# A change to a kernel

A Trainium2 kernel in Tile. Each change is traced through the code before it is run; then its result is given, and at the end why.

## The inputs

From the reference program:

~~~python
D_MODEL = 1024
BATCH = 1
SEQ = 2048
DEPTH = 1
MEM_LEN = 256
RMS_EPS = 1e-6
RW_HEADS = 8
RW_HEAD_DIM = 64
RW_WIDTH = RW_HEADS * RW_HEAD_DIM
DECAY_LORA = 64
AAA_LORA = 64
LNX_EPS = 64e-5
L2_EPS = 1e-12
SW_HEADS = 8
SW_KV_HEADS = 2
SW_GROUP = SW_HEADS // SW_KV_HEADS
SW_HEAD_DIM = 64
SW_WIDTH = SW_HEADS * SW_HEAD_DIM
SW_KV_WIDTH = SW_KV_HEADS * SW_HEAD_DIM
WINDOW = 128
BLOCK = 128
ROPE_THETA = 10000.0
NEG_INF = -1e30
X_HEADS = 4
X_HEAD_DIM = 128
X_WIDTH = X_HEADS * X_HEAD_DIM
N_BRANCHES = 3
IN_SPLITS = (RW_WIDTH, RW_WIDTH, RW_WIDTH, DECAY_LORA, AAA_LORA, RW_WIDTH,
             SW_WIDTH, SW_KV_WIDTH, SW_KV_WIDTH, SW_WIDTH,
             X_WIDTH, X_WIDTH,
             N_BRANCHES * D_MODEL)
IN_WIDTH = sum(IN_SPLITS)
kernel_name = 'hybrid_rwkv7_swa_sink_memxattn_gated'
~~~

The reference program's inputs, by name, type and shape:

~~~text
x: float32 [1, 2048, 1024]
mem: float32 [1, 256, 1024]
positions: int32 [1, 2048]
norm_g: float32 [1, 1024]
mem_norm_g: float32 [1, 1024]
w_in: float32 [1, 1024, 7552]
mu_rkv: float32 [1, 3, 512]
mu_wa: float32 [1, 2, 64]
w0: float32 [1, 512]
w2: float32 [1, 64, 512]
a0: float32 [1, 512]
a2: float32 [1, 64, 512]
k_k: float32 [1, 512]
k_a: float32 [1, 512]
r_k: float32 [1, 8, 64]
lnx_g: float32 [1, 512]
lnx_b: float32 [1, 512]
q_norm_g: float32 [1, 64]
k_norm_g: float32 [1, 64]
sinks: float32 [1, 8]
xq_norm_g: float32 [1, 128]
xk_norm_g: float32 [1, 128]
w_mem_kv: float32 [1, 1024, 1024]
w_proj_a: float32 [1, 512, 1024]
w_proj_b: float32 [1, 512, 1024]
w_proj_c: float32 [1, 512, 1024]
w_out: float32 [1, 1024, 1024]
~~~

## The kernel

This version passes the check below. Parts that the changes do not touch are left out, as marked.

~~~python
import math
from contextlib import ExitStack
import numpy as np
import concourse.bass as bass
import concourse.tile as tile
from concourse import mybir
F32 = mybir.dt.float32
F32R = mybir.dt.float32r
BF16 = mybir.dt.bfloat16
I32 = mybir.dt.int32
AF = mybir.ActivationFunctionType
ALU = mybir.AluOpType
AX = mybir.AxisListType
PSUM = bass.MemoryType.PSUM
T, D, M = 2048, 1024, 256
TB = 512
NG = 12
NRT = 6
PASSES = 4
RING = 10
C = 64
NC_ = TB // C
EPS = 1e-6
DEC = 0.5 * math.exp(-0.5)
B_R, B_K, B_V, B_WA, B_ZA, B_Q, B_SK, B_SV, B_ZB, B_XQ, B_ZC, B_G = 0, 4, 8, 12, 13, 17, 21, 22, 23, 27, 31, 35
PV = {}
# ... lines 27 to 32 left out
NPV = _n
LAT = {"PE": 200, "DVE": 45, "ACT": 35, "POOL": 80, "SP": 30}
NAMES = {mybir.EngineType.PE: "PE", mybir.EngineType.DVE: "DVE", mybir.EngineType.Activation: "ACT",
         mybir.EngineType.Pool: "POOL", mybir.EngineType.SP: "SP"}
class Step:
    def __init__(self, ins, masks):
        self.ins, self.eng = ins, NAMES[ins.engine]
        self.reads, self.writes = ([self.region(a.bass_ap, masks) for a in aps if getattr(a, "bass_ap", None) is not None]
                                   for aps in (ins.ins, ins.outs))
        self.reads, self.writes = ([r for r in l if r] for l in (self.reads, self.writes))
        self.before, self.after, self.opens, self.end, self.held = set(), [], [], None, set()
        self.bytes = 512 * self.n((self.writes + self.reads)[0]) if self.is_dma() else 0
        getattr(self, "cost_" + ("SP" if self.bytes else self.eng))()
    def is_dma(self):
        return isinstance(self.ins, mybir.InstDMA)
    @staticmethod
    def region(ap, masks):
        t, dims = ap.tensor, tuple(tuple(d) for d in ap.ap)
        if not hasattr(t, "source_name"):
            return None
        if t._space != bass.MemoryType.SB:
            return t.name, 1, 1, dims, t._space == PSUM, ap.dtype
        row = math.prod(list(t.shape)[1:])
        key = dims, ap.offset, row
        if key not in masks:
            p, f = divmod(ap.offset, row)
            m = 1 << f
# ... lines 60 to 62 left out
            masks[key] = sum(1 << q for q in range(p // 32, (p + dims[0][1] - 1) // 32 + 1)), m
        return (t.name, *masks[key], dims, False, ap.dtype)
    def n(self, r):
        return math.prod(d[1] for d in r[3][1:])
# ... lines 67 to 80 left out
    def cost_ACT(self):
        r = self.reads[0]
        self.dur = (170 if r[4] else 206) + 0.83 * self.n(r) + 90 * max(0, len(self.reads) - 1)
        if self.ins.func == AF.Sin:
            self.dur += 1300
        self.busy = self.dur - 85
    def cost_DVE(self):
        r, two = self.reads[0] if self.reads else self.writes[0], sum(self.n(x) > 1 for x in self.reads) > 1
        slow = two or r[4] or type(self.ins).__name__ not in ("InstTensorScalarPtr", "InstTensorCopy", "InstMemset")
        self.dur = 155 + (1.05 if slow else 0.53) * self.n(r) + 30 * (len(self.reads) - 1)
        if getattr(self.ins, "is_tensor_tensor_scan", False):
            self.dur = 150 + 2.1 * self.n(r)
        self.busy = max(60, self.dur - 85)
    def cost_POOL(self):
        n = self.n(self.writes[0])
        two = len(self.reads) > 1
        self.dur = (1300 if n > 256 else 900 if n > 64 else 450 + 150 * n) if two else 180 + 0.8 * n
        self.busy = self.dur + 80
    def cost_SP(self):
        self.dur, self.busy = 2200, 420
def steps(instructions, manual, ahead=1000):
# ... lines 102 to 129 left out
    def __init__(self, bufs):
        self.free, self.queue = [None] * bufs, []
# ... lines 132 to 149 left out
    orders = {e: [] for e in clock}
    missing = {s: len(s.before) for s in todo}
    def seen_by(s, b):
        if b.eng == s.eng:
            return 0 if s.eng == "PE" else b.end + 30
        return b.end + LAT[s.eng]
    def room(s):
        at, s.held = 0.0, set()
        for name in s.opens:
            t = tags[source[name]]
            if t.queue[heads[source[name]]] != name or not t.free:
                return None
            old = t.free[0]
            if old:
                at = max([at] + [seen_by(s, b) for b in last[old].values()])
                s.held = s.held | set(last[old].values())
        return at
    def offer(s):
        at = room(s)
        if at is None:
            parked.add(s)
            ready[s.eng].pop(s, None)
        else:
            parked.discard(s)
            ready[s.eng][s] = max([at] + [seen_by(s, b) for b in s.before])
# ... lines 175 to 179 left out
    for _ in todo:
# ... lines 181 to 186 left out
        at, e = best
# ... lines 188 to 249 left out
def order(tc, manual):
    todo = steps(list(tc.nc.cur_bb.bb.instructions), manual)
    tries = []
    for _ in range(PASSES):
        orders = lay_out(tc, todo)
        tries.append((max(s.end for l in orders.values() for s in l), len(tries), orders))
# ... lines 256 to 258 left out
    orders = min(tries, key=lambda t: t[:2])[2]
    how = mybir.DependencyInfo(mybir.DependencyClass.NoSync, mybir.DependencyReason.DATA)
    for l in orders.values():
        for a, b in zip(l, l[1:]):
            tc.add_manual_dep(b.ins, a.ins.name, how, reason="order")
def build(tc, A, nsb=4):
    nc = tc.nc
    es = ExitStack()
    V, S, G, PE = nc.vector, nc.scalar, nc.gpsimd, nc.tensor
    def pool(name, bufs, **kw):
        return es.enter_context(tc.tile_pool(name=name, bufs=bufs, **kw))
    fp = pool("fp", 1)
    hp = pool("hp", 1)
    wp = pool("wp", RING)
    rp = pool("rp", 1)
# ... lines 274 to 277 left out
    cp = pool("cp", 1)
    xp = pool("xp", 1)
    def g2(dt=F32, shape=(128, TB)):
        return gp_.tile(list(shape), dt, name="g2")
    ps = pool("ps", 1, space=PSUM)
    def mm_ps():
        return ps.tile([128, 512], F32, name="mm", bufs=2)
    def rw_ps():
        return ps.tile([128, 512], F32, name="rw", bufs=2)
    def s_ps():
        return ps.tile([128, 512], F32, name="as_", bufs=2)
    def o_ps():
        return ps.tile([128, 512], F32, name="oo", bufs=1)
    manual = {}
    def behind(later, earlier, done=False):
        manual.setdefault(later.ins.name, []).append(earlier.ins.name)
        tc.add_manual_dep(later.ins, earlier.ins.name, mybir.DependencyInfo(
            mybir.DependencyClass.Sync if done else mybir.DependencyClass.NoSync, mybir.DependencyReason.DATA), reason="order")
    def const(name, shape, src=None):
        t = (bp if name == "ident" else fp if name == "eye32" else cp).tile(shape, F32, name="c_" + name)
        nc.sync.dma_start(t, A[name] if src is None else src)
        return t
# ... lines 300 to 304 left out
    ident = const("ident", [128, 128])
    pv = const("pv", [128, NPV])
    x0 = []
    for h in (0, 2):
        x0.append([])
        for i in (h, h + 1):
            x0[-1].append([])
            for u in range(2):
                xt = g2() if h else rp.tile([128, TB], F32, name="rt", bufs=NRT)
# ... lines 314 to 319 left out
    gmask = cp.tile([128, 128], BF16, name="gmask")
    amask = bp.tile([128, 256], BF16, name="amask")
    def pcol(name, i=0):
        o, w = PV[name]
        return pv[:, o + i:o + i + 1]
    def pcols(name):
        o, w = PV[name]
        return pv[:, o:o + w]
    dv = fp.tile([128, 64], F32, name="dv")
    DV = {}
    def derive(name, w):
        o = sum(x[1] for x in DV.values())
        DV[name] = (o, w)
        return dv[:, o:o + w]
    def dcol(name, i=0):
        return dv[:, DV[name][0] + i:DV[name][0] + i + 1]
    for nm in ("mu_r", "mu_k", "mu_v", "mu_wa"):
# ... lines 337 to 342 left out
    smask = bp.tile([128, TB], BF16, name="smask")
    G.memset(smask, 1.0)
    G.memset(smask.rearrange("p (c t) -> p c t", t=C)[:, :, 0], 0.0)
    mhalf = cp.tile([128, 32], F32, name="mhalf")
    G.memset(mhalf, -0.5)
    def rpow(out, in_, add, scale=1.0):
        if scale == 1.0:
            G.tensor_scalar(out, in_, add, None, op0=ALU.add)
        else:
            G.tensor_scalar(out, in_, scale, add, op0=ALU.mult, op1=ALU.add)
        n = out.shape[-1]
        G.tensor_tensor(out, out, mhalf[:, :n], op=ALU.pow)
    dp = pool("dp", 1, space=bass.MemoryType.DRAM)
    kept = {}
    def wblock(src, key=None):
        w = wp.tile([128, 2, 512], F32R, name="whl")
# ... lines 359 to 361 left out
        raw = wp.tile([128, 512], F32, name="whl")
# ... lines 363 to 365 left out
        if key is not None and nsb > 1:
            kept[key] = dp.tile([128, 2, 512], F32, name=f"k{len(kept)}")
            nc.sync.dma_start(kept[key], w.bitcast(F32))
        return w[:, 0], w[:, 1]
    def wtiles(src, k, key=None):
        for b in range(2):
            hi, lo = (t.rearrange("p (k c) -> p k c", k=k // 2) for t in wblock(src[:, b * 512:(b + 1) * 512], key and key + (b,)))
            for j in range(k // 2):
                yield hi[:, j], lo[:, j]
    def gemm3(out, pairs):
        n = len(pairs)
        for i, ((lh, ll), (rh, rl)) in enumerate(pairs):
            PE.matmul(out, lh, rh, start=i == 0, stop=False)
            PE.matmul(out, lh, rl, start=False, stop=False)
            PE.matmul(out, ll, rh, start=False, stop=i == n - 1)
    def norm_T(src_rows, ntile, g, hi, lo, ahead=None):
        ss = xp.tile([128, 4, 2], F32, name="ss", bufs=2)
        rs = xp.tile([128, 4], F32, name="rs", bufs=2)
        def load(h):
            xs = []
            for i in (h, h + 1):
                xs.append([tmp(), tmp()])
                for u in range(2):
                    nc.scalar.dma_start(xs[-1][u], src_rows(i)[:, u * 512:(u + 1) * 512])
            return xs
        for h in range(0, ntile, 2):
            xs = ahead[h // 2] if ahead else load(h)
            for i, xt in zip((h, h + 1), xs):
                for u in range(2):
                    sq = rp.tile([128, 512], BF16, name="ibc", bufs=2)
# ... lines 396 to 414 left out
    def proj(blk, hT, n=TB):
        o = mm_ps()
        gemm3(o[:, :n], [(w, (hT[0][:, k, :n], hT[1][:, k, :n])) for k, w in enumerate(wtiles(A["w_in"][blk], 8, ("in", blk)))])
        return o
    def tok_stat(sq, nh, ntile, out):
        rhs = bones if nh == 2 else ones1
        for i in range(ntile):
            PE.matmul(out[:, i * nh:(i + 1) * nh], sq[:, i * 128:(i + 1) * 128], rhs, start=True, stop=True)
    bones2 = cp.tile([128, 128], F32R, name="bones2")
    V.tensor_copy(bones2.rearrange("p (a b) -> p a b", b=64), bones.unsqueeze(2).to_broadcast([128, 2, 64]))
    ones1 = cp.tile([128, 1], F32, name="ones1")
    V.memset(ones1, 1.0)
    def bcast_T(out, st, nh, ntile):
        w = 128 // nh
        rep = tmp()[:, :ntile * 128]
        V.tensor_copy(rep.rearrange("p (a b) -> p a b", b=w), st[:, :ntile * nh].unsqueeze(2).to_broadcast([128, ntile * nh, w]))
        for i in range(ntile):
            PE.transpose(out[:, i * 128:(i + 1) * 128], rep[:, i * 128:(i + 1) * 128], ident)
    cosT = bp.tile([128, TB], F32, name="cosT")
    sinT = bp.tile([128, TB], F32, name="sinT")
    def rope_tables(b):
        TWO_PI = 2 * math.pi
        parts, rest = [], TWO_PI
        for _ in range(3):
# ... lines 439 to 467 left out
    HALVES = [(i + 16) % 32 for i in range(32)]
    def rope(out, u):
        sh = g2()
        V.stream_shuffle(sh, u, HALVES)
        V.tensor_tensor(u, u, cosT, op=ALU.mult)
        V.tensor_tensor(sh, sh, sinT, op=ALU.mult)
        V.tensor_tensor(out, u, sh, op=ALU.add)
    Kd = [dp.tile([128, 2, M], F32, name=f"mk{h}") for h in range(4)]
    Vd = dp.tile([128, 2, 512], F32, name="mv")
    def hT_tiles():
        return (hp.tile([128, 8, TB], F32R, name="hH"), hp.tile([128, 8, TB], F32R, name="hL"))
    def mem_norm():
        m4 = [[mp.tile([128, 2, M], F32R, name="mB") for _ in range(4)] for _ in range(2)]
        norm_T(None, 2, pcols("mem_norm_g"), *m4, ahead=[mem0])
        return [[t[k // 2][:, k % 2] for k in range(8)] for t in m4]
    LRd = dp.tile([128, 4, 512], F32, name="lr")
    def low_rank():
        for i, h, l in ((0, EV, OD), (1, OD, EV)):
            raw, hi, lo = g2(), g2(F32R), g2(F32R)
            nc.sync.dma_start(raw, A["w2a2"][i])
            S.activation(hi, raw, AF.Copy)
            G.memset(lo[l].bitcast(F32), 0.0)
            V.tensor_tensor(lo[h], raw[h], hi[h].bitcast(F32), op=ALU.subtract)
            for u, t in ((0, hi), (1, lo)):
                nc.sync.dma_start(LRd[:, 2 * i + u], t.bitcast(F32))
    def low_split(t):
        out = []
        for h, l in ((EV, OD), (OD, EV)):
            x = rp.tile([128, TB], F32R, name="lr%d" % len(out))
            S.activation(x[h], t[h], AF.Copy)
            V.tensor_tensor(x[l], t[h], x[h].bitcast(F32), op=ALU.subtract)
            out.append(x)
        return out
    def mem_kv(mT):
        kgs, sts = {}, {}
        def keys(h):
            o = mm_ps()[:, :M]
            gemm3(o, [(w, (mT[0][k], mT[1][k])) for k, w in enumerate(wtiles(A["w_mk"][h], 8))])
            sq = g2()[:, :M]
            S.activation(sq, o, AF.Square)
            kg = g2()[:, :M]
            S.activation(kg, o, AF.Copy, scale=dcol("xg"))
            kgs[h] = sq, kg
        def stats(h):
            st = s_ps()
            tok_stat(kgs[h][0], 1, 2, st)
            rs = xp.tile([128, 8], F32, name="st8", bufs=2)
            V.tensor_copy(rs[:, :2], st[:, :2])
            rpow(rs[:, :2], rs[:, :2], EPS, 1.0 / 128)
            sts[h] = rs
        def scaled(h):
            kg = kgs[h][1]
            bc = s_ps()
            bcast_T(bc, sts[h], 1, 2)
            V.tensor_tensor(kg, kg, bc[:, :M], op=ALU.mult)
            km = rp.tile([128, 2, M], F32R, name="km", bufs=2)
            S.activation(km[:, 0], kg, AF.Copy)
            V.tensor_tensor(km[:, 1], kg, km[:, 0].bitcast(F32), op=ALU.subtract)
            nc.sync.dma_start(Kd[h], km.bitcast(F32))
        o = [o_ps(), s_ps()]
        for h in range(6):
# ... lines 529 to 538 left out
            for k in range(4 * h - 16, 4 * h - 12):
                wh, wl = wblock(A["w_mv"][k])
                for i in range(2):
                    sl = slice(i * 128, (i + 1) * 128)
                    PE.matmul(o[i], mT[0][k][:, sl], wh, start=k == 0, stop=False)
                    PE.matmul(o[i], mT[0][k][:, sl], wl, start=False, stop=False)
                    PE.matmul(o[i], mT[1][k][:, sl], wh, start=False, stop=k == 7)
        for i in range(2):
            t = g2()
            S.activation(t, o[i], AF.Copy)
            nc.sync.dma_start(Vd[:, i], t)
        yield 9.836
    carry = [cp.tile([128, 13], F32, name=f"carry{i}") for i in range(2)]
    G.memset(carry[0], 0.0)
    Sst = bp.tile([128, 4, 64], F32, name="Sst")
    G.memset(Sst, 0.0)
    Pt = cp.tile([128, NC_, 65], F32, name="Pt")
    G.memset(Pt, 1.0)
    def chunks(t):
        return t.rearrange("p (c t) -> p c t", t=C)
    def shift(o, blk, mu, omu, sb, tag, bufs=1):
        t = rp.tile([128, TB], F32, name=tag, bufs=bufs)
        S.activation(t, o, AF.Copy, scale=omu)
        V.scalar_tensor_tensor(t[:, 1:], o[:, :TB - 1], mu, t[:, 1:], op0=ALU.mult, op1=ALU.add)
        V.scalar_tensor_tensor(t[:, 0:1], carry[sb % 2][:, blk:blk + 1], mu, t[:, 0:1], op0=ALU.mult, op1=ALU.add)
        V.tensor_copy(carry[1 - sb % 2][:, blk:blk + 1], o[:, TB - 1:TB])
        return t
    def tmp(tag="rt", bufs=NRT):
        return rp.tile([128, TB], F32, name=tag, bufs=bufs)
    EV, OD = slice(0, 64), slice(64, 128)
    pend = []
    def rwkv_prep(p, i, Z, sb, hT, lwla, group):
        def big(name):
            if not i:
                return rp.tile([128, NC_, 128], F32, name=name)
            t = wp.tile([128, NC_, 128], F32, name="whl")
            G.memset(t[:, 0, 0:1], 0.0)
            return t
        QE, QO, AB, BK = (big(n) for n in ("QE", "QO", "AB", "BK"))
        bk = BK.rearrange("p c (s t) -> p c s t", t=C)
        kp = proj(B_K + p, hT)
        k = shift(kp, B_K + p, pcol("mu_k", p), dcol("omu_k", p), sb, "rk_")
        w4 = xp.tile([128, 4, 128], F32R, name="w4", bufs=2)
        nc.sync.dma_start(w4.bitcast(F32), LRd[:, :, p * 128:(p + 1) * 128])
        pw, pa = rw_ps(), rw_ps()
        for d, o in enumerate((pw, pa)):
            for u in range(2):
                PE.matmul(o, w4[:, 2 * d + u], lwla[d], start=u == 0, stop=u == 1)
        th = tmp()
        S.activation(th, pw, AF.Tanh, scale=0.5, bias=dcol("hw0", p))
        ta = tmp()
        S.activation(ta, pa, AF.Tanh, scale=0.5, bias=dcol("ha0", p))
        V.tensor_scalar(th, th, 1.0, None, op0=ALU.add)
        cum = tmp()
        V.tensor_tensor_scan(cum, smask, th, 0.0, ALU.mult, ALU.add)
        S.activation(Pt[:, :, 1:], chunks(cum), AF.Exp, scale=-DEC)
        Pl = xp.tile([128, NC_], F32, name="Pl", bufs=4)
        S.activation(Pl, Pt[:, :, C], AF.Copy)
        iP = tmp()
        S.activation(iP, cum, AF.Exp, scale=DEC)
        while pend:
            pend.pop(0)()
        yield 10.317
        sq = tmp()
        S.activation(sq, k, AF.Square, scale=pcol("k_k", p))
        st = rw_ps()
        tok_stat(sq, 2, 4, st)
        rs = xp.tile([128, 8], F32, name="st8", bufs=2)
        V.tensor_scalar(rs, st[:, :8], 1e-24, None, op0=ALU.max)
        V.reciprocal(rs, rs)
        rs2 = rw_ps()
        bcast_T(rs2, rs, 2, 4)
        kkh = tmp()
        V.tensor_scalar(kkh, k, dcol("hk_k", p), None, op0=ALU.mult)
        t1 = tmp()
        V.tensor_tensor(chunks(t1), chunks(kkh), Pt[:, :, :C], op=ALU.mult)
        for Q, h in ((QE, EV), (QO, OD)):
            V.scalar_tensor_tensor(Q[h, :, :C], chunks(t1)[h], -2.0, chunks(rs2)[h], op0=ALU.mult, op1=ALU.mult)
        t2 = tmp()
        V.scalar_tensor_tensor(t2, ta, 1.0, kkh, op0=ALU.add, op1=ALU.mult)
        for s, h in ((0, EV), (1, OD)):
            V.tensor_tensor(bk[h, :, s], chunks(t2)[h], chunks(iP)[h], op=ALU.mult)
        f = tmp()
        S.activation(f, ta, AF.Identity, scale=dcol("hk_a", p), bias=dcol("ohk_a", p))
        V.tensor_tensor(k, k, f, op=ALU.mult)
        for s, h in ((1, EV), (0, OD)):
            V.tensor_tensor(bk[h, :, s], chunks(k)[h], chunks(iP)[h], op=ALU.mult)
        rpj = proj(B_R + p, hT)
        r = shift(rpj, B_R + p, pcol("mu_r", p), dcol("omu_r", p), sb, "rr_")
        for Q, h in ((QE, EV), (QO, OD)):
            V.tensor_tensor(Q[h, :, C:], chunks(r)[h], Pt[h, :, 1:], op=ALU.mult)
        V.scalar_tensor_tensor(r, r, dcol("hr_k", p), k, op0=ALU.mult, op1=ALU.mult)
        rkh, rkl = (rp.tile([128, TB], F32R, name="rt", bufs=NRT) for _ in range(2))
        S.activation(rkh, r, AF.Copy)
        V.tensor_tensor(rkl, r, rkh.bitcast(F32), op=ALU.subtract)
        yield 12
        pb = rw_ps()
        PE.matmul(pb, bones2, rkh, start=True, stop=False)
        PE.matmul(pb, bones2, rkl, start=False, stop=True)
        yt = yp.tile([128, TB], F32, name="ya")
        S.activation(yt, pb, AF.Copy)
        for c0 in range(0, NC_, 4):
            two = ((QE, EV, OD), (QO, OD, EV))
            gs = [rw_ps().rearrange("p (c t) -> p c t", c=4) for _ in two]
            for c in range(4):
                for (Q, h, oh), g in zip(two, gs):
                    PE.matmul(g[:, c], BK[h, c0 + c], Q[h, c0 + c], start=True, stop=True)
            for (Q, h, oh), g in zip(two, gs):
                V.tensor_tensor(AB[h, c0:c0 + 4], g[h], gmask[h].unsqueeze(1).to_broadcast([64, 4, 128]), op=ALU.mult)
                V.tensor_tensor(Q[oh, c0:c0 + 4], g[oh], gmask[oh].unsqueeze(1).to_broadcast([64, 4, 128]), op=ALU.mult)
        Nc = rp.tile([128, NC_, 32], F32, name="Nc")
        for q in range(4):
            qs = slice(32 * q, 32 * q + 32)
            S.activation(Nc[qs], AB[qs, :, 32 * (q % 2):32 * (q % 2) + 32], AF.Copy)
        yield 6.862
        Y = rp.tile([128, NC_, 32], F32, name="Yi")
        V.tensor_copy(Y, eye32.unsqueeze(1).to_broadcast([128, NC_, 32]))
        for s in range(31):
            n = 31 - s
            bc = rp.tile([128, NC_, 32], F32, name="ibc", bufs=2)
            V.stream_shuffle(bc[:, :, :n], Nc[:, :, s + 1:], [s] * 32)
            V.tensor_tensor(bc[:, :, :n], bc[:, :, :n], Y[:, :, s:s + 1].to_broadcast([128, NC_, n]), op=ALU.mult)
            V.tensor_tensor(Y[:, :, s + 1:], Y[:, :, s + 1:], bc[:, :, :n], op=ALU.add)
        yield 18.909
        X = rp.tile([128, NC_, 32], F32, name="ibc", bufs=2)
        V.transpose(X.rearrange("p a b -> p (a b)"), Y.rearrange("p a b -> p (a b)"))
        for q in range(4):
            qs = slice(32 * q, 32 * q + 32)
            S.activation(AB[qs, :, 32 * (q % 2):32 * (q % 2) + 32], Y[qs], AF.Copy)
        vp = proj(B_V + p, hT)
        v = shift(vp, B_V + p, pcol("mu_v", p), dcol("omu_v", p), sb, "rk_")
        pks = [rw_ps().rearrange("p (c t) -> p c t", c=4) for _ in range(2)]
        for c in range(NC_):
            PE.transpose(pks[c // 4][:, c % 4], BK[:, c], ident)
        for k in range(2):
            S.activation(BK[:, 4 * k:4 * k + 4], pks[k], AF.Copy)
        R = rp.tile([128, NC_, 32], F32, name="ibc", bufs=2)
        pr = rw_ps().rearrange("p (c t) -> p c t", t=32)
        po = pr[:, NC_:]
        halves = [(slice(b, b + 32), slice(b + 32, b + 64)) for b in (0, 64)]
        for c in range(NC_):
            for u, l in halves:
                PE.matmul(pr[l, c], AB[u, c, 32:64], X[u, c], start=True, stop=True)
        for u, l in halves:
            V.tensor_copy(R[l], pr[l, :NC_])
        V.tensor_tensor(yt, yt, v, op=ALU.mult)
        pv_ = rw_ps().rearrange("p (c e v) -> p c e v", c=NC_ // 2, e=2)
        for c in range(NC_ // 2):
            PE.transpose(pv_[:, c].rearrange("p e v -> p (e v)"), v[:, 2 * c * C:2 * (c + 1) * C], ident)
        Zc = Z[:, i].rearrange("p e (c o) v -> p e c o v", o=2)
        for o, h in enumerate((EV, OD)):
            S.activation(Zc[OD, 0, :, o], pv_[h, :, 0], AF.Copy)
            S.activation(Zc[EV, 1, :, o], pv_[h, :, 1], AF.Copy)
        for c in range(NC_):
            for u, l in halves:
                PE.matmul(po[u, c], R[l, c], Y[l, c], start=True, stop=True)
        for u, l in halves:
            S.activation(AB[u, :, 32:64], po[u, :NC_], AF.Copy)
        yield 2.967
        for e, h in ((0, EV), (1, OD)):
            S.activation(Z[h, i, e, 0], Sst[h, p], AF.Copy)
        group.append((p, (QE, QO), AB, BK, Pl, yt))
    def rwkv_chain(group, Z, hT, yas):
        n = len(group)
        per = NC_ // n
        HH = [(i, e, h, g) for i, g in enumerate(group) for e, h in ((0, EV), (1, OD))]
        ycs = []
        def burst(ms, prev=None, after=()):
            for m in ms:
                for u in after:
                    behind(m, u, True)
                if prev:
                    behind(m, prev)
                after, prev = (), m
            return prev
        def yslot(i, c, e):
            return yps[OD if (c + e) % 2 else EV, i, c % per // 2, e]
        def from_u(c):
            return [PE.matmul(yslot(i, c, e), g[2][h, c, C:], Z[h, i, e, c], start=False, stop=i == n - 1 and c % per == per - 1) for i, e, h, g in HH]
        upds = []
        for c in range(NC_):
            if c % per == 0:
                yps = ps.tile([128, n, per // 2, 2, C], F32, name="yps", bufs=1)
            pw = rw_ps()[:, :n * C].rearrange("p (i t) -> p i t", i=n)
            prev = burst([PE.matmul(pw[h, i], g[1][e][:, c, :C], Z[:, i, e, c], start=True, stop=True) for i, e, h, g in HH], None, upds)
            burst([PE.matmul(yslot(i, c, e), g[1][e][:, c, C:], Z[:, i, e, c], start=i == 0 and c % per == 0, stop=False) for i, e, h, g in HH], prev)
            W = rp.tile([128, n, C], F32, name="W", bufs=1)
            V.tensor_copy(W, pw)
            SP = rp.tile([128, n, C], F32, name="SP", bufs=1)
            for i, e, h, g in HH:
                S.activation(SP[h, i], Z[h, i, e, c], AF.Copy, scale=g[4][h, c:c + 1])
            pu = rw_ps()[:, :n * C].rearrange("p (i t) -> p i t", i=n)
            prev = burst([PE.matmul(pu[h, i], g[2][h, c, :C], W[h, i], start=True, stop=True) for i, e, h, g in HH])
            if c % per:
                prev = burst(from_u(c - 1), prev)
            V.tensor_copy(Z[EV, :n, 0, c], pu[EV])
            upd = V.tensor_copy(Z[OD, :n, 1, c], pu[OD])
            pS = rw_ps()[:, :n * 2 * C].rearrange("p (i e t) -> p i e t", i=n, e=2)
            prev = burst([PE.matmul(pS[:, i], g[3][:, c], Z[:, i, :, c], start=True, stop=True) for i, g in enumerate(group)], prev, [upd])
            upds = [V.scalar_tensor_tensor(Sst[h, g[0]] if c == NC_ - 1 else Z[h, i, e, c + 1], pS[h, i, e], g[4][h, c:c + 1], SP[h, i], op0=ALU.mult, op1=ALU.add)
                    for i, e, h, g in HH]
            yield 4.247
            if c % per == per - 1:
                burst(from_u(c), prev, upds[:1])
                mean = xp.tile([128, 8], F32, name="st8", bufs=2)
                V.tensor_reduce(mean, yps.rearrange("p i t e v -> p (i t e) v"), axis=AX.X, op=ALU.add)
                V.tensor_scalar(mean, mean, 1.0 / C, None, op0=ALU.mult)
                for i in range(n):
                    if c < per:
                        ycs.append(tmp())
                    V.tensor_tensor(chunks(ycs[i])[:, c // per * per:(c // per + 1) * per], yps[:, i].rearrange("p t e v -> p (t e) v"),
                                    mean[:, i * per:(i + 1) * per].unsqueeze(2).to_broadcast([128, per, C]), op=ALU.subtract)
        for (p, _, _, _, _, yt), yc in zip(group, ycs):
            ysq = tmp()
            S.activation(ysq, yc, AF.Square)
            var = xp.tile([128, 8], F32, name="var", bufs=2)
            V.tensor_reduce(var, chunks(ysq), axis=AX.X, op=ALU.add)
            rpow(var, var, 64e-5, 1.0 / C)
            z = silu2(B_ZA + p, hT)
            def rest(p=p, yt=yt, yc=yc, var=var, z=z):
                V.tensor_tensor(chunks(yc), chunks(yc), var.unsqueeze(2).to_broadcast([128, NC_, C]), op=ALU.mult)
                pt = rw_ps()
                for i in range(4):
                    PE.transpose(pt[:, i * 128:(i + 1) * 128], yc[:, i * 128:(i + 1) * 128], ident)
                yn = tmp()
                S.activation(yn[EV], pt[EV], AF.Identity, scale=dcol("hlnx_g", p)[EV], bias=dcol("hlnx_b", p)[EV])
                yo, po_ = (t.rearrange("p (i a t) -> p i a t", a=2, t=C) for t in (yn[OD], pt[OD]))
                for a in range(2):
                    S.activation(yo[:, :, a], po_[:, :, 1 - a], AF.Identity, scale=dcol("hlnx_g", p)[OD], bias=dcol("hlnx_b", p)[OD])
                V.tensor_tensor(yt, yt, yn, op=ALU.add)
                V.tensor_tensor(yt, yt, z, op=ALU.mult)
                yas.append(yt)
            pend.append(rest)
        yield 10.587
    def silu2(blk, hT):
        o = proj(blk, hT)
        t = g2()
        S.activation(t, o, AF.Tanh, scale=0.5)
        V.scalar_tensor_tensor(t, t, 1.0, o, op0=ALU.add, op1=ALU.mult)
        return t
    def split_y(y, yh, yl, br, j, sb):
        a = yp.tile([128, TB], F32R, name="yh")
        b = yp.tile([128, TB], F32R, name="yl")
        S.activation(a, y, AF.Copy)
        V.tensor_tensor(b, y, a.bitcast(F32), op=ALU.subtract)
        yh.append(a)
        yl.append(b)
    def cross_head(h, sb, hT, yh, yl):
        km = rp.tile([128, 2, M], F32R, name="km", bufs=2)
        nc.sync.dma_start(km.bitcast(F32), Kd[h])
        vm = rp.tile([128, 2, 128], F32, name="vm", bufs=2)
        nc.sync.dma_start(vm, Vd[:, :, h * 128:(h + 1) * 128])
        o = proj(B_XQ + h, hT)
        qh, ql = g2(F32R), g2(F32R)
        S.activation(qh, o, AF.Copy)
        V.tensor_tensor(ql, o, qh.bitcast(F32), op=ALU.subtract)
        sq = g2()
        S.activation(sq, o, AF.Square)
        yield 1.717
        st = s_ps()
        tok_stat(sq, 1, 4, st)
        rs = xp.tile([128, 8], F32, name="st8", bufs=2)
        V.tensor_copy(rs[:, :4], st[:, :4])
        rpow(rs[:, :4], rs[:, :4], 128 * EPS)
        mx = xp.tile([128, 8], F32, name="mx", bufs=2)
        sps = []
        for t2 in range(2):
            sp = s_ps().rearrange("p (a m) -> p a m", a=2)
            for i in range(2):
                tk = slice((2 * t2 + i) * 128, (2 * t2 + i + 1) * 128)
                gemm3(sp[:, i], [((qh[:, tk], ql[:, tk]), (km[:, 0], km[:, 1]))])
            V.tensor_reduce(mx[:, 2 * t2:2 * t2 + 2], sp, axis=AX.X, op=ALU.max)
            sps.append(sp)
        V.scalar_tensor_tensor(mx[:, :4], mx[:, :4], -1.0, rs[:, :4], op0=ALU.mult, op1=ALU.mult)
        prs = []
        for t2 in range(2):
            pr = g2(shape=(128, 2, M))
            for i in range(2):
                q = 2 * t2 + i
                S.activation(pr[:, i], sps[t2][:, i], AF.Exp, scale=rs[:, q:q + 1], bias=mx[:, q:q + 1],
                             accum_out=mx[:, 4 + q:5 + q])
            prs.append(pr)
        dn = xp.tile([128, 8], F32, name="dn", bufs=2)
        V.tensor_scalar(dn[:, :4], mx[:, 4:], 2.0, None, op0=ALU.mult)
        V.reciprocal(dn[:, :4], dn[:, :4])
        yield 5.667
        oo = o_ps()
        for t2 in range(2):
            pt = s_ps().rearrange("p (k i t) -> p k i t", k=2, i=2)
            for i in range(2):
                q = 2 * t2 + i
                V.tensor_scalar(prs[t2][:, i], prs[t2][:, i], dn[:, q:q + 1], None, op0=ALU.mult)
                for kt in range(2):
                    PE.transpose(pt[:, kt, i], prs[t2][:, i, kt * 128:(kt + 1) * 128], ident)
            pts = g2(shape=(128, 2, 256))
            S.activation(pts.rearrange("p k t -> p (k t)"), pt.rearrange("p k i t -> p (k i t)"), AF.Copy)
            for kt in range(2):
                PE.matmul(oo[:, t2 * 256:(t2 + 1) * 256], vm[:, kt], pts[:, kt], start=kt == 0, stop=kt == 1)
        yield 3
        z = silu2(B_ZC + h, hT)
        V.tensor_tensor(z, oo, z, op=ALU.mult)
        split_y(z, yh, yl, "c", h, sb)
        yield 6.427
    kH = bp.tile([128, 2, 128 + TB], F32R, name="KsH")
    kL = bp.tile([128, 2, 128 + TB], F32R, name="KsL")
    vt = bp.tile([128, 5, 128], F32, name="Vt")
    def swa_kv(sb, hT):
# ... lines 846 to 854 left out
        S.activation(kg, kp, AF.Copy, scale=pcol("k_g"))
        st = s_ps()
        tok_stat(sq, 2, 4, st)
        rs = xp.tile([128, 8], F32, name="st8", bufs=2)
# ... lines 859 to 863 left out
        V.tensor_tensor(kg, kg, bc, op=ALU.mult)
# ... lines 865 to 873 left out
        pt = s_ps()
# ... lines 875 to 877 left out
    def swa_pair(j, sb, hT, yh, yl):
# ... lines 879 to 883 left out
        S.activation(qg, qp, AF.Copy, scale=pcol("q_g"))
# ... lines 885 to 892 left out
        rs = xp.tile([128, 8], F32, name="st8", bufs=2)
# ... lines 894 to 896 left out
        mx = xp.tile([128, 4, 4], F32, name="mxs", bufs=2)
# ... lines 898 to 916 left out
        dn = xp.tile([128, 4, 2], F32, name="dns", bufs=2)
# ... lines 918 to 925 left out
        V.tensor_scalar(dn, dn, 2.0, None, op0=ALU.mult)
# ... lines 927 to 929 left out
        for b in range(4):
# ... lines 931 to 938 left out
            P_ = g2(shape=(128, 2, 2, 128))
            S.activation(P_[:, :, kb0:], pt[:, :, kb0:], AF.Copy)
            for kb in range(kb0, 2):
                for i, h in enumerate((EV, OD)):
                    PE.matmul(ops_[h, b * 128:(b + 1) * 128], vt[:, b + kb, g * 64:(g + 1) * 64], P_[:, i, kb], start=kb == kb0, stop=kb == 1)
        yield 4
        z = silu2(B_ZB + j, hT)
        V.tensor_tensor(z, ops_, z, op=ALU.mult)
        split_y(z, yh, yl, "b", j, sb)
        yield 6
    def gate(i, o, hT):
        gp = proj(B_G + 8 * i + o, hT)
        t = g2()
        S.activation(t, gp, AF.Tanh, scale=0.5)
        return t
    def merge(i, yh, yl, accs, hT, first=False, orange=range(8), gates=None):
        for o in orange:
# ... lines 956 to 960 left out
            if first:
                acc = mp.tile([128, TB], F32, name="mB")
# ... lines 963 to 967 left out
    def output(sb, accs):
        mh, ml = [], []
        for o in range(8):
            a = g2(F32R)
            S.activation(a, accs[o], AF.Copy)
            b = mp.tile([128, TB], F32R, name="mB")
            V.tensor_tensor(b, accs[o], a.bitcast(F32), op=ALU.subtract)
            mh.append(a)
            ml.append(b)
        for n in range(2):
            op = [mm_ps(), s_ps(), mm_ps(), s_ps()]
            last = n == 1 and sb == nsb - 1
            ws = [wblock(A["w_out"][n, k], ("out", n, k)) for k in range(8)] if last else None
            def add(k, tt, wh, wl):
                tk = slice(tt * 128, (tt + 1) * 128)
                PE.matmul(op[tt], mh[k][:, tk], wh, start=k == 0, stop=False)
                PE.matmul(op[tt], mh[k][:, tk], wl, start=False, stop=False)
                PE.matmul(op[tt], ml[k][:, tk], wh, start=False, stop=k == 7)
            for k in range(0 if last else 8):
                w = wblock(A["w_out"][n, k], ("out", n, k))
# ... lines 988 to 997 left out
    def masks():
        for t, n in ((gmask, "gmask"), (amask, "amask")):
            full = g2()[:, :t.shape[1]]
            nc.sync.dma_start(full, A[n])
            G.tensor_copy(t, full)
    def x_norm(sb):
        t = hT_tiles()
        norm_T(lambda i: A["x"][sb * TB + i * 128:sb * TB + (i + 1) * 128, :], 4, pcols("norm_g"), *t, ahead=None if sb else x0)
        return t
    mT = mem_norm()
    hT = x_norm(0)
    low_rank()
    masks()
    for _ in mem_kv(mT):
        pass
    for sb in range(nsb):
        wa = proj(B_WA, hT)
        lwla = shift(wa, B_WA, pcol("mu_wa"), dcol("omu_wa"), sb, "rt", NRT)
        S.activation(lwla[EV], lwla[EV], AF.Tanh)
        lwla = low_split(lwla)
        yas = []
        ya, yb, yc_ = ([], []), ([], []), ([], [])
        accs = []
        def stream_r():
            n = 2 if sb else 1
            for p0 in range(0, 4, n):
                group, Z = [], rp.tile([128, 2, 2, NC_, C], F32, name="Z")
                for p in range(p0, p0 + n):
                    yield from rwkv_prep(p, p - p0, Z, sb, hT, lwla, group)
                yield from rwkv_chain(group, Z, hT, yas)
            while pend:
                pend.pop(0)()
            yield 0.412
        def stream_f():
            for h in range(4):
                yield from cross_head(h, sb, hT, *yc_)
            rope_tables(sb)
            yield from swa_kv(sb, hT)
            yield 6.938
            for j in range(4):
                yield from weave(swa_pair(j, sb, hT, *yb), merge(2, *yc_, accs, hT, first=True, orange=(2 * j, 2 * j + 1)))
            yield from merge(1, *yb, accs, hT)
            for o in range(8):
                gates.append(gate(0, o, hT))
                yield 5.908
        gates = []
        def slower(g, f):
            for d in g:
                yield f * d
        for _ in weave(stream_r(), slower(stream_f(), 1.531)):
            pass
        for p in range(4):
            split_y(yas[p], *ya, "a", p, sb)
        for _ in merge(0, *ya, accs, hT, gates=gates):
            pass
# ... lines 1053 to 1057 left out
def weave(*gens):
    live = [[0.0, i, g] for i, g in enumerate(gens)]
    now = 0.0
    while live:
        live.sort(key=lambda x: x[:2])
        e = live[0]
        try:
            d = next(e[2])
        except StopIteration:
            live.pop(0)
            continue
        e[0] += d
# ... lines 1070 to 1073 left out
def perm64():
    return np.concatenate([np.r_[0:16], np.r_[32:48], np.r_[16:32], np.r_[48:64]])
def host(inputs):
    f = np.float32
    g = {k: np.asarray(v)[0] if k not in ("x", "mem", "positions") else np.asarray(v) for k, v in inputs.items()}
    pm = perm64()
    w = g["w_in"]
# ... lines 1081 to 1084 left out
    A = {}
# ... lines 1086 to 1093 left out
    pvs = {"norm_g": g["norm_g"], "mem_norm_g": g["mem_norm_g"], "mu_r": g["mu_rkv"][0], "mu_k": g["mu_rkv"][1],
           "mu_v": g["mu_rkv"][2], "mu_wa": g["mu_wa"].reshape(-1), "w0": g["w0"], "a0": g["a0"], "k_k": g["k_k"],
           "k_a": g["k_a"], "r_k": g["r_k"].reshape(-1), "lnx_g": g["lnx_g"], "lnx_b": g["lnx_b"],
           "q_g": np.tile(g["q_norm_g"][pm], 2), "k_g": np.tile(g["k_norm_g"][pm], 2),
           "xq_g": g["xq_norm_g"], "xk_g": g["xk_norm_g"]}
    A["pv"] = np.concatenate([pvs[n].reshape(PV[n][1], 128).T for n in PV], axis=1)
    A["sinks"] = np.broadcast_to(g["sinks"][None, :], (128, 8))
    A["w2a2"] = np.stack([np.concatenate([g[n], g[n]], axis=0) for n in ("w2", "a2")])
    A["ident"] = np.eye(128, dtype=f)
    pI, cI = np.arange(128)[:, None], np.arange(128)[None, :]
    A["gmask"] = np.where(cI < 64, pI % 64 < cI, pI % 64 <= cI - 64).astype(f)
# ... lines 1105 to 1109 left out
    inv = INV[ch % 32]
    A["ropec"] = np.stack([inv, np.where(ch < 32, -1.0, 1.0).astype(f)], axis=1)
    return {k: np.ascontiguousarray(v) for k, v in A.items()}
INV = (10000.0 ** (-np.arange(32) / 32)).astype(np.float32)
def kernel(**inputs):
# ... lines 1115 to 1118 left out
    for n, a in host(inputs).items():
        arrays["in_" + n] = a
        A[n] = nc.dram_tensor("in_" + n, a.shape, mybir.dt.from_np(a.dtype), kind="ExternalInput").ap()
    A["out"] = nc.dram_tensor("out_0", (T, D), F32, kind="ExternalOutput").ap()
# ... lines 1123 to 1127 left out
~~~

## The check

Each version is built for the chip and then run in the instruction-level simulator with its race detector on. The run must end, and the outputs must be finite and agree with the reference within bounds. A version can fail by a data race, a semaphore race, a deadlock, NaN or inf, wrong values, a read of memory that it has not written, or a refusal by the build. The simulator fills memory that was never written with NaN and refuses most reads of bytes that still belong to an earlier tile. Tile gives a tile its slot at its first write; tiles of one tag take their slots in the order in which the code first writes them, while other ready work may be reordered; a deadlock over slots is found when the kernel is built.

## Change 1, to the kernel above

~~~diff
--- before.py
+++ after.py
@@ -16,8 +16,8 @@
 TB = 512
 NG = 12
 NRT = 6
-PASSES = 4
-RING = 10
+PASSES = 3
+RING = 9
 C = 64
 NC_ = TB // C
 EPS = 1e-6
@@ -566,15 +566,11 @@
     def tmp(tag="rt", bufs=NRT):
         return rp.tile([128, TB], F32, name=tag, bufs=bufs)
     EV, OD = slice(0, 64), slice(64, 128)
-    pend = []
-    def rwkv_prep(p, i, Z, sb, hT, lwla, group):
-        def big(name):
-            if not i:
-                return rp.tile([128, NC_, 128], F32, name=name)
-            t = wp.tile([128, NC_, 128], F32, name="whl")
-            G.memset(t[:, 0, 0:1], 0.0)
-            return t
-        QE, QO, AB, BK = (big(n) for n in ("QE", "QO", "AB", "BK"))
+    FT = rp.tile([128, NC_, 4, 128], F32, name="FT")
+    Vs = rp.tile([128, 4, NC_, C], F32, name="Vs")
+    Pl = cp.tile([128, 2, 4, NC_], F32, name="Pl")
+    def rwkv_prep(p, sb, hT, lwla, group):
+        QE, QO, BK, AB = (FT[:, :, u] for u in range(4))
         bk = BK.rearrange("p c (s t) -> p c s t", t=C)
         kp = proj(B_K + p, hT)
         k = shift(kp, B_K + p, pcol("mu_k", p), dcol("omu_k", p), sb, "rk_")
@@ -592,12 +588,9 @@
         cum = tmp()
         V.tensor_tensor_scan(cum, smask, th, 0.0, ALU.mult, ALU.add)
         S.activation(Pt[:, :, 1:], chunks(cum), AF.Exp, scale=-DEC)
-        Pl = xp.tile([128, NC_], F32, name="Pl", bufs=4)
-        S.activation(Pl, Pt[:, :, C], AF.Copy)
+        S.activation(Pl[:, sb % 2, p], Pt[:, :, C], AF.Copy)
         iP = tmp()
         S.activation(iP, cum, AF.Exp, scale=DEC)
-        while pend:
-            pend.pop(0)()
         yield 10.317
         sq = tmp()
         S.activation(sq, k, AF.Square, scale=pcol("k_k", p))
@@ -646,6 +639,7 @@
             for (Q, h, oh), g in zip(two, gs):
                 V.tensor_tensor(AB[h, c0:c0 + 4], g[h], gmask[h].unsqueeze(1).to_broadcast([64, 4, 128]), op=ALU.mult)
                 V.tensor_tensor(Q[oh, c0:c0 + 4], g[oh], gmask[oh].unsqueeze(1).to_broadcast([64, 4, 128]), op=ALU.mult)
+        G.tensor_tensor(BK, BK, Pl[:, sb % 2, p].unsqueeze(2).to_broadcast([128, NC_, 128]), op=ALU.mult)
         Nc = rp.tile([128, NC_, 32], F32, name="Nc")
         for q in range(4):
             qs = slice(32 * q, 32 * q + 32)
@@ -685,91 +679,106 @@
         pv_ = rw_ps().rearrange("p (c e v) -> p c e v", c=NC_ // 2, e=2)
         for c in range(NC_ // 2):
             PE.transpose(pv_[:, c].rearrange("p e v -> p (e v)"), v[:, 2 * c * C:2 * (c + 1) * C], ident)
-        Zc = Z[:, i].rearrange("p e (c o) v -> p e c o v", o=2)
+        Vc = Vs[:, p].rearrange("p (c o) v -> p c o v", o=2)
         for o, h in enumerate((EV, OD)):
-            S.activation(Zc[OD, 0, :, o], pv_[h, :, 0], AF.Copy)
-            S.activation(Zc[EV, 1, :, o], pv_[h, :, 1], AF.Copy)
+            S.activation(Vc[OD, :, o], pv_[h, :, 0], AF.Copy)
+            S.activation(Vc[EV, :, o], pv_[h, :, 1], AF.Copy)
         for c in range(NC_):
             for u, l in halves:
                 PE.matmul(po[u, c], R[l, c], Y[l, c], start=True, stop=True)
         for u, l in halves:
             S.activation(AB[u, :, 32:64], po[u, :NC_], AF.Copy)
+        D = [dp.tile([128, NC_, w, 128], F32, name=f"f{sb}{p}{w}") for w in (3, 1)]
+        nc.sync.dma_start(D[0], FT[:, :, :3])
+        nc.sync.dma_start(D[1], FT[:, :, 3:])
         yield 2.967
-        for e, h in ((0, EV), (1, OD)):
-            S.activation(Z[h, i, e, 0], Sst[h, p], AF.Copy)
-        group.append((p, (QE, QO), AB, BK, Pl, yt))
-    def rwkv_chain(group, Z, hT, yas):
+        group.append((p, D, yt))
+    def burst(ms, prev=None, after=()):
+        for m in ms:
+            for u in after:
+                behind(m, u, True)
+            if prev:
+                behind(m, prev)
+            after, prev = (), m
+        return prev
+    def rwkv_chain(group, sb, hT, yas):
         n = len(group)
-        per = NC_ // n
-        HH = [(i, e, h, g) for i, g in enumerate(group) for e, h in ((0, EV), (1, OD))]
-        ycs = []
-        def burst(ms, prev=None, after=()):
-            for m in ms:
-                for u in after:
-                    behind(m, u, True)
-                if prev:
-                    behind(m, prev)
-                after, prev = (), m
-            return prev
+        HH = [(i, e, h) for i in range(n) for e, h in ((0, EV), (1, OD))]
+        ycs = [tmp() for _ in range(n)]
+        def states():
+            Z = rp.tile([128, n, 2, C], F32, name="Z", bufs=2)
+            return Z, ((Z[EV, :, 0], EV), (Z[OD, :, 1], OD))
         def yslot(i, c, e):
-            return yps[OD if (c + e) % 2 else EV, i, c % per // 2, e]
-        def from_u(c):
-            return [PE.matmul(yslot(i, c, e), g[2][h, c, C:], Z[h, i, e, c], start=False, stop=i == n - 1 and c % per == per - 1) for i, e, h, g in HH]
-        upds = []
+            return yps[OD if (c + e) % 2 else EV, i, e]
+        def from_u(c, Z, g):
+            return [PE.matmul(yslot(i, c, e), g(i, 3)[h, C:], Z[h, i, e], start=False, stop=i == n - 1 and c % 2 == 1) for i, e, h in HH]
+        def factors(c):
+            Fs = []
+            for j in range(0, n, 2):
+                Fs.append(wp.tile([128, 2, 4, 128], F32, name="whl"))
+                for u in range(2):
+                    nc.sync.dma_start(Fs[-1][:, u, :3], group[j + u][1][0][:, c])
+                    nc.sync.dma_start(Fs[-1][:, u, 3:], group[j + u][1][1][:, c])
+            return lambda i, u: Fs[i // 2][:, i % 2, u]
+        Z, halves = states()
+        for z, h in halves:
+            S.activation(z, Sst[h], AF.Copy)
+        upds, old = [], None
         for c in range(NC_):
-            if c % per == 0:
-                yps = ps.tile([128, n, per // 2, 2, C], F32, name="yps", bufs=1)
+            g = factors(c)
+            G.tensor_copy(Z[OD, :, 0], Vs[OD, :, c])
+            G.tensor_copy(Z[EV, :, 1], Vs[EV, :, c])
+            if c % 2 == 0:
+                yps = ps.tile([128, n, 2, C], F32, name="yps", bufs=1)
             pw = rw_ps()[:, :n * C].rearrange("p (i t) -> p i t", i=n)
-            prev = burst([PE.matmul(pw[h, i], g[1][e][:, c, :C], Z[:, i, e, c], start=True, stop=True) for i, e, h, g in HH], None, upds)
-            burst([PE.matmul(yslot(i, c, e), g[1][e][:, c, C:], Z[:, i, e, c], start=i == 0 and c % per == 0, stop=False) for i, e, h, g in HH], prev)
+            prev = burst([PE.matmul(pw[h, i], g(i, e)[:, :C], Z[:, i, e], start=True, stop=True) for i, e, h in HH], None, upds)
+            burst([PE.matmul(yslot(i, c, e), g(i, e)[:, C:], Z[:, i, e], start=i == 0 and c % 2 == 0, stop=False) for i, e, h in HH], prev)
             W = rp.tile([128, n, C], F32, name="W", bufs=1)
             V.tensor_copy(W, pw)
             SP = rp.tile([128, n, C], F32, name="SP", bufs=1)
-            for i, e, h, g in HH:
-                S.activation(SP[h, i], Z[h, i, e, c], AF.Copy, scale=g[4][h, c:c + 1])
+            for z, h in halves:
+                G.tensor_tensor(SP[h], z, Pl[h, sb % 2, :, c:c + 1].to_broadcast([64, n, C]), op=ALU.mult)
             pu = rw_ps()[:, :n * C].rearrange("p (i t) -> p i t", i=n)
-            prev = burst([PE.matmul(pu[h, i], g[2][h, c, :C], W[h, i], start=True, stop=True) for i, e, h, g in HH])
-            if c % per:
-                prev = burst(from_u(c - 1), prev)
-            V.tensor_copy(Z[EV, :n, 0, c], pu[EV])
-            upd = V.tensor_copy(Z[OD, :n, 1, c], pu[OD])
-            pS = rw_ps()[:, :n * 2 * C].rearrange("p (i e t) -> p i e t", i=n, e=2)
-            prev = burst([PE.matmul(pS[:, i], g[3][:, c], Z[:, i, :, c], start=True, stop=True) for i, g in enumerate(group)], prev, [upd])
-            upds = [V.scalar_tensor_tensor(Sst[h, g[0]] if c == NC_ - 1 else Z[h, i, e, c + 1], pS[h, i, e], g[4][h, c:c + 1], SP[h, i], op0=ALU.mult, op1=ALU.add)
-                    for i, e, h, g in HH]
-            yield 4.247
-            if c % per == per - 1:
-                burst(from_u(c), prev, upds[:1])
-                mean = xp.tile([128, 8], F32, name="st8", bufs=2)
-                V.tensor_reduce(mean, yps.rearrange("p i t e v -> p (i t e) v"), axis=AX.X, op=ALU.add)
-                V.tensor_scalar(mean, mean, 1.0 / C, None, op0=ALU.mult)
+            prev = burst([PE.matmul(pu[h, i], g(i, 3)[h, :C], W[h, i], start=True, stop=True) for i, e, h in HH])
+            if c % 2:
+                prev = burst(from_u(c - 1, *old), prev)
+            upds = [V.tensor_copy(z, pu[h]) for z, h in halves]
+            pS = rw_ps()[:, :n * C].rearrange("p (i t) -> p i t", i=n)
+            prev = burst([PE.matmul(pS[h, i], g(i, 2)[:, e * C:(e + 1) * C], Z[:, i, e], start=True, stop=True) for i, e, h in HH], prev, upds[1:])
+            if c % 2:
+                burst(from_u(c, Z, g), prev)
+            old = Z, g
+            if c < NC_ - 1:
+                Z, halves = states()
+            upds = [V.tensor_tensor(z if c < NC_ - 1 else Sst[h], pS[h], SP[h], op=ALU.add) for z, h in halves]
+            yield 5.5
+            if c % 2:
                 for i in range(n):
-                    if c < per:
-                        ycs.append(tmp())
-                    V.tensor_tensor(chunks(ycs[i])[:, c // per * per:(c // per + 1) * per], yps[:, i].rearrange("p t e v -> p (t e) v"),
-                                    mean[:, i * per:(i + 1) * per].unsqueeze(2).to_broadcast([128, per, C]), op=ALU.subtract)
-        for (p, _, _, _, _, yt), yc in zip(group, ycs):
+                    S.activation(chunks(ycs[i])[:, c - 1:c + 1], yps[:, i], AF.Copy)
+        for (p, _, yt), yc in zip(group, ycs):
+            mean = xp.tile([128, 8], F32, name="st8", bufs=2)
+            V.tensor_reduce(mean, chunks(yc), axis=AX.X, op=ALU.add)
+            V.tensor_scalar(mean, mean, 1.0 / C, None, op0=ALU.mult)
+            V.tensor_tensor(chunks(yc), chunks(yc), mean.unsqueeze(2).to_broadcast([128, NC_, C]), op=ALU.subtract)
             ysq = tmp()
             S.activation(ysq, yc, AF.Square)
             var = xp.tile([128, 8], F32, name="var", bufs=2)
             V.tensor_reduce(var, chunks(ysq), axis=AX.X, op=ALU.add)
             rpow(var, var, 64e-5, 1.0 / C)
             z = silu2(B_ZA + p, hT)
-            def rest(p=p, yt=yt, yc=yc, var=var, z=z):
-                V.tensor_tensor(chunks(yc), chunks(yc), var.unsqueeze(2).to_broadcast([128, NC_, C]), op=ALU.mult)
-                pt = rw_ps()
-                for i in range(4):
-                    PE.transpose(pt[:, i * 128:(i + 1) * 128], yc[:, i * 128:(i + 1) * 128], ident)
-                yn = tmp()
-                S.activation(yn[EV], pt[EV], AF.Identity, scale=dcol("hlnx_g", p)[EV], bias=dcol("hlnx_b", p)[EV])
-                yo, po_ = (t.rearrange("p (i a t) -> p i a t", a=2, t=C) for t in (yn[OD], pt[OD]))
-                for a in range(2):
-                    S.activation(yo[:, :, a], po_[:, :, 1 - a], AF.Identity, scale=dcol("hlnx_g", p)[OD], bias=dcol("hlnx_b", p)[OD])
-                V.tensor_tensor(yt, yt, yn, op=ALU.add)
-                V.tensor_tensor(yt, yt, z, op=ALU.mult)
-                yas.append(yt)
-            pend.append(rest)
-        yield 10.587
+            V.tensor_tensor(chunks(yc), chunks(yc), var.unsqueeze(2).to_broadcast([128, NC_, C]), op=ALU.mult)
+            pt = rw_ps()
+            for i in range(4):
+                PE.transpose(pt[:, i * 128:(i + 1) * 128], yc[:, i * 128:(i + 1) * 128], ident)
+            yn = tmp()
+            S.activation(yn[EV], pt[EV], AF.Identity, scale=dcol("hlnx_g", p)[EV], bias=dcol("hlnx_b", p)[EV])
+            yo, po_ = (t.rearrange("p (i a t) -> p i a t", a=2, t=C) for t in (yn[OD], pt[OD]))
+            for a in range(2):
+                S.activation(yo[:, :, a], po_[:, :, 1 - a], AF.Identity, scale=dcol("hlnx_g", p)[OD], bias=dcol("hlnx_b", p)[OD])
+            V.tensor_tensor(yt, yt, yn, op=ALU.add)
+            V.tensor_tensor(yt, yt, z, op=ALU.mult)
+            yas.append(yt)
+            yield 5.3
     def silu2(blk, hT):
         o = proj(blk, hT)
         t = g2()
@@ -1019,15 +1028,10 @@
         ya, yb, yc_ = ([], []), ([], []), ([], [])
         accs = []
         def stream_r():
-            n = 2 if sb else 1
-            for p0 in range(0, 4, n):
-                group, Z = [], rp.tile([128, 2, 2, NC_, C], F32, name="Z")
-                for p in range(p0, p0 + n):
-                    yield from rwkv_prep(p, p - p0, Z, sb, hT, lwla, group)
-                yield from rwkv_chain(group, Z, hT, yas)
-            while pend:
-                pend.pop(0)()
-            yield 0.412
+            group = []
+            for p in range(4):
+                yield from rwkv_prep(p, sb, hT, lwla, group)
+            yield from rwkv_chain(group, sb, hT, yas)
         def stream_f():
             for h in range(4):
                 yield from cross_head(h, sb, hT, *yc_)
~~~

### Trace

1. The diff, hunk by hunk.
   - Constants: `PASSES` 4 to 3, `RING` 10 to 9 (tag `whl`).
   - `rwkv_prep`: `QE, QO, BK, AB` become slices of one `FT` [128,8,4,128]. `Vs` and `Pl` [128,2,4,8] are made once, and `pend` goes.
   - `Pl` is written at `[:, sb % 2, p]`.
   - New `G.tensor_tensor(BK, BK, Pl...)`.
   - `Zc` becomes `Vc`, a view of `Vs`. `FT` is spilled to two DRAM tiles per (sb, p).
   - `rwkv_chain`: four heads-pairs at once, `Z` with `bufs=2`, factors reloaded per chunk into `whl`, `yps` [128,4,2,64], `ycs` from tag `rt`.
   - `stream_r`: four preps, then one chain.

2. Space in SBUF.
   - Four old factor tiles of 4096 B equal `FT` at 16384 B. Old `Z` at 2·2·8·64·4 = 8192 B equals `Vs`.
   - New `Z` adds 2·2048, `W` and `SP` add 512 each, and `Pl` adds about 128. The ring gives back 4096. Net growth is about 1152 B.
   - The pool total includes left-out lines and cannot be formed. This remains a small unknown.
   - PSUM: mm 2, rw 2, as_ 2, oo 1, yps 1. `yps` is 4·2·64·4 = 2048 B, one bank, so eight banks in all.

3. Is any byte of `FT` spilled before it is written?
   - `Q[h, :, :C]` and `Q[h, :, C:]` fill one half of partitions, and `Q[oh, c0:c0 + 4]` fills the other.
   - `AB[h, c0:c0 + 4]` runs for both h and c0 = 0, 4. `bk[h, :, s]` covers s = 0, 1 on both halves.
   - The spill is emitted after `S.activation(AB[u, :, 32:64], ...)`, the last write. `D[0]` takes u = 0..2 and `D[1]` takes u = 3.
   - The next p overwrites `FT` only after these DMAs have read it, since Tile tracks that on the one tile. Closed.

4. Does scaling BK early change other uses?
   - Its first readers, `PE.matmul(g[:, c], BK[h, c0 + c], ...)`, come before the Pool operation in the code. The only later readers are the transposes.
   - At that point partitions are channels, and `Pl[:, sb % 2, p].unsqueeze(2)` multiplies per channel and chunk. The old code multiplied `pS`, whose partitions are also channels, by the same column.
   - The new update `pS[h] + SP[h]`, with `SP` equal to the state times `Pl`, is the same formula.
   - All Pool operands are in SBUF, as the Trainium skill's PSUM page demands of GpSimd.

5. Factor indices.
   - The old tuple had g[2] = AB and g[3] = BK. In `FT` the order is QE, QO, BK, AB.
   - `g(i, e)` gives Q, `g(i, 3)` serves `pu` and `from_u`, and `g(i, 2)` serves `pS`.
   - For i = 3, `Fs[1][:, 1, u]` was loaded from `group[2 + 1]`. Correct.
   - `pS[h, i]` uses columns e·64..e·64+63, so e = 0 yields channels 0–63 in EV. The old code read exactly those.

6. `Z` by hand.
   - c = 0: `S.activation(z, Sst[h], ...)` fills [EV,:,0] and [OD,:,1]; Pool copies `Vs` into [OD,:,0] and [EV,:,1]. All four quarters exist before `pw` reads `Z[:, i, e]`.
   - `SP` reads z before `V.tensor_copy(z, pu[h])` in the code, so u replaces the state after all state readers. `pS` then reads u and v, and `from_u` reads u.
   - End of c = 0: Z1 takes slot 2 through the update. End of c = 1: Z2 needs the slot of Z0, whose last reader `from_u(0, *old)` was emitted earlier in c = 1.
   - c = 7: no new `Z`; the update goes to `Sst[h]`, [64,4,64] on both sides. Closed.

7. Does the single `yps` bank lose sums to a cleared bit?
   - At c = 0, `start` is true for i = 0 only: e = 0 into EV and e = 1 into OD, so each clears its own two quadrants, first in the `burst` chain.
   - The other columns then overwrite. c = 1 writes (OD, e = 0) and (EV, e = 1), whose bits are still clear. `from_u(0)` and `from_u(1)` add afterwards.
   - The Trainium skill's PSUM page states that clearing is per bank and written quadrants, and that a write without the flag overwrites where the bit is clear. This fits.
   - The ACT copy puts column e at chunk c − 1 + e. The old "(t e)" order was 2t + e, and for c = 7 that gives chunks 6 and 7.
   - The next `yps` reuses the bank only after that copy, through the slot.

8. Can the `whl` ring of 9 deadlock?
   - `Fs` takes 2 per chunk. Even c's pair stays live through c + 1, so at most 4 live.
   - At the yield after even c, 2 are live, and a `proj` adds at most 4 (two w, two raw). Total 6 for that pair and one `proj`.
   - The final `ws` list holds 8 w, which fits. The internals of `wblock` are partly left out.
   - Program order therefore remains executable.

9. Can the six `rt` slots deadlock?
   - `ycs` hold 4 from c = 1. In the tail `ysq` makes 5, and `yn` makes 6 if `ysq` still lives.
   - `bcast_T` in `stream_f` adds one between yields, for 5.
   - `rope_tables` is left out. By the weave it runs near 4·16.811·1.531 = 103, while the chain starts near 4·51.055 = 204, so it does not meet `ycs`. Unseen `swa_pair` lines could use two at most.
   - `rw` has two banks: `pS` waits on `W`'s copy of `pw`, already emitted.

10. DRAM and manual order.
    - Names `f{sb}{p}{w}` are distinct for 32 tiles. The reads of `D[...][:, c]` follow the write under Tile's tracking.
    - `burst` edges all point from later to earlier instructions. `upds[1:]` adds a real wait on the second copy, and Tile adds the data waits on both.
    - `Vs` is rewritten in the next sb only after the chain's readers, by tracked dependencies; `Pl` is written there in its other half, by `sb % 2`.

11. Tail operands.
    - `mean` reduces `chunks(yc)` over 64 to [128,8] after all four copies. `var`, the transposes and the two OD activations are as before, now inline.
    - `yt` lives four deep until `split_y`, the same count as earlier. No `pend` use remains in the printed lines.

12. Weighing.
    - No fault was met. The riskiest new access is `from_u(c - 1, *old)`, which reads the previous `Z` and its factors one chunk late. It closes because it is emitted before `states()` hands that slot on.
    - Left open are the SBUF total (about 1 KiB more) and unseen users of `rt`. The forecast is a pass.

Verdict before the run: it passes the check (chance of passing: 78 in 100).

### Result

The version failed with a data race.

~~~text
PsumBankConflict: PSUM bank conflict (core 0): PE WRITE(yps_3942) and the earlier PE WRITE(yps_3942) both use PSUM bank 7, partitions 64-95, and nothing orders them: the earlier instruction is PE instruction #1724 and engine PE is only synchronized with PE instructions through #1716. PSUM collision: two Tensor Engine matmuls from different row tiles (stationary operands at SBUF partitions 64 and 0, tiling mode 64x64) write the same PSUM bank quadrant (partitions 64-127 and 64-127) without ordering. The PE array runs different row tiles of one tiling mode concurrently; on trn2 this is NRT error 1004 (PSUM_COLLISION) at 4 or more fp32 columns per matmul and silently wrong sums at 1-2 columns.
Prior Instruction I-4143 :  PE Matmult out=[dt.float32@yps_3942_set+33216:[[512, 64], [1, 64]]] in=[dt.float32@Z_3927_set+33216:[[512, 64], [1, 64]], dt.float32@whl_3935_set+66496:[[1024, 64], [1, 64]]] start_tensor_calc=False stop_tensor_calc=False tile_size=(64, 64) tile_position=(64, 64)  update:S[PE_49]+=4
Current Instruction I-4155 :  PE Matmult out=[dt.float32@yps_3942_set+32768:[[512, 64], [1, 64]]] in=[dt.float32@Z_3985_set:[[512, 64], [1, 64]], dt.float32@whl_4093_set+448:[[1024, 64], [1, 64]]] start_tensor_calc=False stop_tensor_calc=False tile_size=(64, 64) tile_position=(0, 64) 
~~~

## Trying a fix

Both lines write `yps_3942`. I-4143 has output and `Z` offset 33216 = 64·512 + 448, so i = 3, e = 1, and `whl` offset 66496 = 64·1024 + 960, factor 3 in OD. It is the last matmul of `from_u(c - 1, *old)`, row tile 64, output OD. I-4155 has output 32768 = 64·512 and `whl` offset 448: i = 0, e = 0 of `from_u(c, Z, g)` at odd c, row tile 0, output also OD. Only queue order links them. The `pS` burst between waits on `upds[1:]`, copies that need only `pu`, so PE is synchronized through #1716, before the eight matmuls #1717 to #1724. The old code gave the closing burst `upds[:1]`, a state update that reads `pS`; the change dropped this wait. The repair tried restores it, hence after the update is emitted, with the chunk's own `Z, g` from `old`. No other printed `from_u` pair on one `yps` lacks a wait.

~~~diff
--- before.py
+++ after.py
@@ -746,10 +746,10 @@
             pS = rw_ps()[:, :n * C].rearrange("p (i t) -> p i t", i=n)
             prev = burst([PE.matmul(pS[h, i], g(i, 2)[:, e * C:(e + 1) * C], Z[:, i, e], start=True, stop=True) for i, e, h in HH], prev, upds[1:])
-            if c % 2:
-                burst(from_u(c, Z, g), prev)
             old = Z, g
             if c < NC_ - 1:
                 Z, halves = states()
             upds = [V.tensor_tensor(z if c < NC_ - 1 else Sst[h], pS[h], SP[h], op=ALU.add) for z, h in halves]
+            if c % 2:
+                burst(from_u(c, *old), prev, upds[:1])
             yield 5.5
             if c % 2:
~~~

The EV update waits for `pS` matmuls that stand behind `from_u(c - 1, *old)` in the queue, so waiting on it orders all eight earlier writes before the closing burst. `old` still names the current `Z` and factors, while the new `Z` takes the slot of chunk c − 1, already fully read in code order. No tile or byte is added. The remaining risk is a later fault in values or another race that the first one hid. Chance of passing: 86 in 100.

The patched version passed the check.

The run confirms that waiting on `upds[:1]` orders the two bursts, and that no second fault lay behind the first; the patched version was not run on a chip. The patch cures the fault. At odd c it gives up any overlap of the closing burst with the EV state update. "copies that need only `pu`" is too narrow: they overwrite state that `pw` and the state matmuls into `yps` read, all issued before `pu`.

## Why change 1 failed

The rule, in the message and the Trainium skill's PSUM page, is that different row tiles of one tiling mode may not write one bank quadrant unordered. In `from_u`, e picks the row tile through `g(i, 3)[h, C:]`, while `OD if (c + e) % 2 else EV` picks the output half, so successive chunks meet in one half from different row tiles.

Before the change, `burst(from_u(c), prev, upds[:1])` parted the last pair of each `yps`; elsewhere successive `from_u` were parted by the next `pw` waiting on `upds`.

Chip harm is unclear: the page measures such collisions, but eight full-row `pS` matmuls lie between here.

The trace in hindsight. Step 10 fell short: its sentences do not order the two `from_u` bursts. It accepted "`upds[1:]` adds a real wait on the second copy" without asking which PE instructions that copy waits for. The diff shows `burst(from_u(c), prev, upds[:1])` becoming `burst(from_u(c, Z, g), prev)`, and `prev` gives only a NoSync edge.

Step 7 worked the `yps` bank for cleared bits and noted that c = 1 swaps halves. It never set stationary rows beside output partitions: (0,0) and (64,64) at c = 0, (0,64) and (64,0) at c = 1. The row-tile warning is on the same PSUM page as the rule that step cited.

Step 12 named `from_u(c - 1, *old)` as riskiest, the right call, but closed it on slot order alone. The index sums in steps 5 and 6 hold, and the run met no fault in the space that step 2 left open.

To carry over. When a change moves matmuls on row tiles smaller than the array that write one PSUM bank, or drops a completion wait between them, tabulate the row tile and output half of each. Any two that share a quadrant from different row tiles of one tiling mode need a wait covering the earlier one's completion or an explicit drain between them; a NoSync edge is neither.
